# A change to a kernel

A Trainium2 kernel in raw Bass for eight cores. Each change is traced through the code before it is run; then its result is given, and at the end why.

## The inputs

From the reference program:

~~~python
D_MODEL = 4096
BATCH = 4
SEQ = 2048
DEPTH = 1
DEC_BATCH = 128
DEC_SEQ = 1
E_A = D_MODEL // 2
CHUNK_A = 128
A_GROUPS = 16
A_GROUP_DIM = E_A // A_GROUPS
E_B = D_MODEL // 2
B_HEAD_DIM = 128
B_HEADS = E_B // B_HEAD_DIM
CHUNK_B = 64
COL_U = 0
COL_V = COL_U + E_A
COL_ZA = COL_V + E_A
COL_Q = COL_ZA + E_A
COL_F = COL_Q + E_B
COL_I = COL_F + E_B
COL_ZB = COL_I + E_B
COL_GA = COL_ZB + E_B
COL_GB = COL_GA + D_MODEL
N_COLS = COL_GB + D_MODEL
EPS = 1e-6
def setup_inputs(seed: int = 0) -> dict:
    key = jax.random.key(seed)
    ks = jax.random.split(key, 20)
    f32 = jnp.float32
    nrm = lambda k, shape, s: jax.random.normal(k, shape, f32) * s
    return {
        'x_prompt': nrm(ks[0], (BATCH, SEQ, D_MODEL), 1.0),
        'x_sample': nrm(ks[1], (DEC_BATCH, DEC_SEQ, D_MODEL), 1.0),
        'state_hgrn': nrm(ks[2], (DEPTH, DEC_BATCH, B_HEADS, B_HEAD_DIM, B_HEAD_DIM), 0.5),
        'lb_logits': nrm(ks[3], (DEPTH + 1, E_B), 1.0),
        'g_pre': 1.0 + nrm(ks[4], (DEPTH, D_MODEL), 0.05),
        'w_in': nrm(ks[5], (DEPTH, D_MODEL, N_COLS), D_MODEL ** -0.5),
        'ln_g': 1.0 + nrm(ks[6], (DEPTH, E_A), 0.05),
        'ln_b': nrm(ks[7], (DEPTH, E_A), 0.02),
        'w_s': nrm(ks[8], (DEPTH, A_GROUPS, CHUNK_A, CHUNK_A), CHUNK_A ** -0.5),
        'b_s': 1.0 + nrm(ks[9], (DEPTH, A_GROUPS, CHUNK_A), 0.1),
        'g_onorm': 1.0 + nrm(ks[10], (DEPTH, E_B), 0.05),
        'w_pa': nrm(ks[11], (DEPTH, E_A, D_MODEL), E_A ** -0.5),
        'w_pb': nrm(ks[12], (DEPTH, E_B, D_MODEL), E_B ** -0.5),
        'w_o': nrm(ks[13], (DEPTH, D_MODEL, D_MODEL), D_MODEL ** -0.5),
        'g_post': 1.0 + nrm(ks[14], (DEPTH, D_MODEL), 0.05),
    }
~~~

## The kernel

This version passes the check below. Parts that the changes do not touch are left out, as marked.

~~~python
import contextlib
import numpy as np
import concourse.bass as bass
import concourse.mybir as mybir
from concourse.bass_utils import run_bass_kernel_spmd
F32 = mybir.dt.float32
BF16 = mybir.dt.bfloat16
AF = mybir.ActivationFunctionType
ALU = mybir.AluOpType
EPS = 1e-6
D = 4096
KC = D // 128
E = D // 2
H = E // 128
NP = 512
NS = 16
NPASS = 2
NCORES = 8
NT = NP + NS
NB = NP // 128
NCH = NP // 64
# ... lines 22 to 26 left out
NTP = (NT, NP)
# ... lines 28 to 31 left out
NPACK = KC + 5 * H
SEMS = (
    "const_in pack_in const_ok const_act "
    "x_g0 x_g1 x_g2 x_g3 x_g4 x_g5 x_g6 x_g7 x_in0 x_in1 x_in2 x_in3 x_in4 x_in5 x_in6 x_in7 x_in8 x_sq x_acc x_r x_ev "
    "yst0 yst1 yst2 yst3 yst4 yst5 yst6 yst7 yin0 yin1 yin2 yin3 xin0 xin1 xin2 xin3 gpi0 gpi1 po "
# ... lines 37 to 43 stand in the diff
class Counts:
    def __init__(self):
        self.total = {}
        self.reached = {}
    def begin(self):
        self.total = {}
    def up(self, sem, key, by=1):
        self.total[sem] = self.total.get(sem, 0) + by
        self.reached[sem, key] = self.total[sem]
        return by
    def at(self, sem, key):
        return self.reached.get((sem, key), 1)
# ... lines 56 to 65 left out
        for cp in range(D // 256):
# ... lines 67 to 72 left out
MAIN0 = NPASS * H
# ... lines 74 to 81 left out
def build_program(cnt):
    nc = bass.Bass("TRN2", target_bir_lowering=False)
    cnt.begin()
    up, at = cnt.up, cnt.at
    def din(name, shape):
        return nc.dram_tensor(name, list(shape), F32, kind="ExternalInput").ap()
    def dout(name, shape):
        return nc.dram_tensor(name, list(shape), F32, kind="ExternalOutput").ap()
    xp_d = din("xp", [NTOK, D])
    xTp_d = din("xTp", [NPASS, KC, 128, NP])
    xTm_d = [din("xTm%d" % p, [KC, 128, NTP[p]]) for p in range(NPASS)]
    xs_d = din("xs", [NSAMP, D])
    st_d = din("st", [NSAMP, H, 128, 128])
    w_d = {name: din(name, [n, 128, kcn * WB]) for name, (n, kcn) in W_SHAPES.items()}
    lng_d = din("ln_g", [E])
    lnb_d = din("ln_b", [E])
    ws_d = din("w_sT", [128, H * 128])
    bs_d = din("b_s", [H, 128])
    gpost_d = din("g_post", [D])
    c_pack_d = din("c_pack", [128, NPACK])
# ... lines 102 to 114 stand in the diff
        return es.enter_context(nc.sbuf_tensor(name, list(shape), dt))
    BSET_B = 8 * NT * 4 + 4 * NP * 2 + 2 * NB * 128 * 2 + 128 * 4 + NS * 128 * 4 + NCH * 128 * 2 + 128 * 4
    R2_B = BSET_B
    R1_B = KC * NT * 2 + 2 * H * NT * 2
    R3_B = max(KC * NT * 2, BSET_B, 2 * D * 4)
    R1 = sb("R1", [128, R1_B // 4], F32)
    R2 = sb("R2", [128, R2_B // 4], F32)
    R3 = sb("R3", [128, R3_B // 4], F32)
    WS = [sb("WS%d" % i, [128, KC, WB], BF16) for i in range(NWS)]
    Sf = sb("Sf", [128, H, 128], F32)
    pack = sb("pack", [128, NPACK], F32)
    identb = sb("identb", [128, 128], BF16)
# ... lines 127 to 133 stand in the diff
    Rsm = sb("Rsm", [NS, H, NS], BF16)
    small = sb("small", [128, 160], F32)
    ssq = sb("ssq", [128, (NB + 1) * (D // 256)], F32)
    junkO = sb("junkO", [128, 256], BF16)
    epsb = sb("epsb", [128, 1], F32)
    mhalf = sb("mhalf", [128, 1], F32)
    gpreT = pack[:, 0:KC]
    lbT, lb1T, gonT, bs0, w00 = [pack[:, KC + H * i:KC + H * (i + 1)] for i in range(5)]
    ps = es.enter_context(nc.psum_tensor("ps", [128, 8, 512], F32))
    S = {n: es.enter_context(nc.semaphore(n)) for n in SEMS}
    def view(R, off, shape, dt, parts=128):
        n = int(np.prod(shape[1:]))
        nbytes = n * (2 if dt == BF16 else 4)
        assert off % 4 == 0 and nbytes % 4 == 0
        ap = R[0:parts, off // 4:(off + nbytes) // 4]
        if dt != F32:
            ap = ap.bitcast(dt)
        if len(shape) == 3:
            ap = ap.rearrange("p (a b) -> p a b", a=shape[1])
        return ap
    YA0 = KC * NT * 2
    XT = [view(R1, 0, [128, KC, NP], BF16), view(R1, YA0, [128, KC, NP], BF16)]
    XT += [view(R1, 0, [128, KC, NTP[p]], BF16) for p in range(NPASS)]
    YA = [view(R1, YA0, [128, H, NTP[p]], BF16) for p in range(NPASS)]
    YB = [view(R1, YA0 + H * NT * 2, [128, H, NTP[p]], BF16) for p in range(NPASS)]
    g_tm = view(R1, YA0, [128, NB, E], F32)
    y_tm = view(R1, 0, [128, NB, D], F32)
    MERGED = [view(R3, 0, [128, KC, NTP[p]], BF16) for p in range(NPASS)]
    lng_b = view(R3, 0, [128, E], F32)
    lnb_b = view(R3, E * 4, [128, E], F32)
    bsb = view(R3, 2 * E * 4, [128, H, 128], F32)
    gs = view(R3, 2 * E * 4 + H * 128 * 4, [NS, E], F32, parts=NS)
    vn_bf = view(R2, 0, [128, NB, E], BF16)
# ... lines 167 to 173 stand in the diff
            self.A = []
            for i in range(8):
                self.A.append(view(R, o, [128, nt], F32))
                o += NT * 4
            bf = []
# ... lines 179 to 196 left out
    SIN0 = 8 * NT * 4 + 4 * NP * 2 + 2 * NB * 128 * 2 + 128 * 4
# ... lines 198 to 200 left out
    class XPrep:
        def __init__(self, xi):
# ... lines 203 to 216 left out
            else:
                at0 = lambda i: view(R1, YA0 + NT * 4 * i, [128, self.n], F32)
# ... lines 219 to 221 left out
    XP = [XPrep(xi) for xi in range(2 * NPASS)]
    mst = view(R1, YA0 + 24576, [128, NP], F32)
    mstT = view(R1, YA0 + 26624, [128, 128], F32)
    init = view(R1, YA0 + 30720, [128, 256], F32)
    identf, trif = init[:, 0:128], view(R3, NT * 4 * 5, [128, 128], F32)
    def x_steps(step):
# ... lines 228 to 238 stand in the diff
        return SETS[width(n)][n % 2]
    def width(n):
        return NP if n < MAIN0 else NTP[(n - MAIN0) // H]
    def samples(n):
        return width(n) > NP
    def halves(ap2d):
        return ap2d.rearrange("p (a b) -> p a b", a=2)
    BK_D0, BK_D1, BK_ATT, BK_O = 4, 5, 6, 7
# ... lines 247 to 250 left out
    def tensor_program(pe):
# ... lines 252 to 281 left out
        def fm_matmul(nfm, key, W, c0, src, kcn, by="act_ev"):
            b = fm_banks(nfm, key, by)
            hw = src.shape[2] // 2
            for kc in range(kcn):
                for hf in range(2):
                    mm = pe.matmul(ps[:, b + hf, 0:hw], W[:, kc, c0:c0 + 128], src[:, kc, hf * hw:(hf + 1) * hw],
                                   start=kc == 0, stop=kc == kcn - 1)
            mm.then_inc(S["proj"], up("proj", key))
        def tm_matmul(b, key, src, col0, rows, W, c0, cols):
            for kc in range(KC):
                mm = pe.matmul(ps[0:rows, b, 0:cols], src[:, kc, col0:col0 + rows], W[:, kc, c0:c0 + cols],
                               start=kc == 0, stop=kc == KC - 1)
            mm.then_inc(S["proj"], up("proj", key))
        def row_factors(xi, pairs):
# ... lines 296 to 298 left out
            for hf in range(2):
                mm = pe.matmul(ps[:, b + hf, 0:half], onesf[:], XP[xi].acc[:, hf * half:(hf + 1) * half], start=True, stop=True)
            mm.then_inc(S["proj"], up("proj", ("R", xi)))
        def proj_i(n, W, c0, src):
            for j in range(NB):
                key = ("I", n, j)
                b = value_bank(key) if n < MAIN0 else tm_bank(4, key)
                tm_matmul(b, key, src, j * 128, 128, W, c0, 128)
            if samples(n):
                key = ("I", n, NB)
                tm_matmul(tm_bank(4, key), key, src, NP, NS, W, c0, 128)
# ... lines 310 to 321 stand in the diff
            tr.then_inc(S["kt"], up("kt", n))
        def state_matmuls(n):
            T = set_of(n)
            pe.wait_ge(S["ktm"], at("ktm", n))
            pe.wait_ge(S["act_ev"], at("act_ev", ("I", n, NB - 1)))
            for c in range(NCH):
                j, half = c // 2, c % 2
                pr = slice(64 * half, 64 * half + 64)
                mm = pe.matmul(ps[:, BK_D0 + half, j * 128:(j + 1) * 128], T.kdec_tm[pr, j, :], T.i_tm[pr, j, :],
                               start=True, stop=True)
            mm.then_inc(S["stm"], up("stm", n))
        def prefix_state(n):
            T = set_of(n)
            pe.wait_ge(S["ktm"], at("ktm", n))
            pe.wait_ge(S["act_ev"], at("act_ev", ("I", n, NB - 1)))
            if n >= 2:
                pe.wait_ge(S["stt"], at("stt", (n - 2, NCH - 1)))
            for j in range(NB):
                mm = pe.matmul(ps[:, state_bank(n), 0:128], T.kdec_tm[:, j, :], T.i_tm[:, j, :], start=j == 0, stop=j == NB - 1)
            mm.then_inc(S["stm"], up("stm", n))
        def prefix_phase(p):
# ... lines 343 to 348 left out
            def first_unit():
                W = wait_weights(0)
# ... lines 351 to 353 left out
                for kc in range(KC):
                    pe.wait_ge(S["x_ev"], at("x_ev", (0, kc)))
                    for hf in range(2):
                        mm = pe.matmul(ps[:, BK_D0 + hf, 0:hw], W[:, kc, 0:128], XT[0][:, kc, hf * hw:(hf + 1) * hw],
# ... lines 358 to 360 left out
                    for j in range(NB):
                        mm = pe.matmul(ps[:, banks[j], 0:128], XT[0][:, kc, j * 128:(j + 1) * 128], W[:, kc, 128:256],
# ... lines 363 to 382 left out
        def a_phase(p):
# ... lines 384 to 386 left out
            for blk in range(E // 256):
                W = wait_weights(V_BLK(p, blk))
                for j in range(TILES[p]):
                    rows = 128 if j < NB else NS
                    tm_matmul(tm_bank(4, ("V", p, blk, j)), ("V", p, blk, j), xT, j * 128, rows, W, 0, 256)
            for gp in range(H // 2):
                W = wait_weights(U_BLK(p, gp))
                for gg in range(2):
                    fm_matmul(2, ("U", p, gp * 2 + gg), W, gg * 128, xT, KC)
                W = wait_weights(ZA_BLK(p, gp))
                for gg in range(2):
                    fm_matmul(2, ("ZA", p, gp * 2 + gg), W, gg * 128, xT, KC)
                if gp == 0:
# ... lines 400 to 403 left out
                    if p > 0:
                        pe.wait_ge(S["on"], at("on", MAIN0 + p * H - 1))
                for gg in range(2):
                    g = gp * 2 + gg
                    if g > 0:
                        pe.wait_ge(S["mxa"], at("mxa", (p, g - 1)))
                        if p == 0:
                            pe.wait_ge(S["mxb"], at("mxb", (p, g - 1)))
                    for j in range(NB):
                        mm = pe.matmul(ps[:, BK_ATT, j * 128:(j + 1) * 128], vn_bf[:, j, g * 128:(g + 1) * 128], wmT[:, g, :],
                                       start=True, stop=True)
                    mm.then_inc(S["mix"], up("mix", (p, g)))
                    if p == 0:
                        mm = pe.matmul(ps[:, BK_D0, 0:NS], vns_bf[:, g * 128:(g + 1) * 128], Rsm[:, g, :], start=True, stop=True)
                        mm.then_inc(S["mixs"], up("mixs", (p, g)))
        def b_phase(p):
            xT = XT[NPASS + p]
            hw = NTP[p] // 2
            def unit(h):
                return MAIN0 + p * H + h
            def proj(h):
                W = wait_weights(IQ_BLK(p, h))
                proj_i(unit(h), W, 0, xT)
            def proj_q(h):
                fm_matmul(2, ("Q", unit(h)), WS[IQ_BLK(p, h) % NWS], 128, xT, KC)
            def gate(h):
# ... lines 430 to 451 stand in the diff
                b = fm_banks(2, ("N", n))
                pe.wait_ge(S["sqs"], at("sqs", (n, 1 if samples(n) else 0)))
                for hf in range(2):
                    mm = pe.matmul(ps[:, b + hf, 0:hw], onesf[:], T.A[2][:, hf * hw:(hf + 1) * hw], start=True, stop=True)
                mm.then_inc(S["proj"], up("proj", ("N", n)))
            def scores(h):
                n = unit(h)
                T = set_of(n)
                pe.wait_ge(S["kb"], at("kb", n))
                pe.wait_ge(S["qb"], at("qb", n))
                if h > 0:
                    pe.wait_ge(S["on"], at("on", n - 1))
                else:
                    pe.wait_ge(S["mxa"], at("mxa", (p, H - 1)))
                for j in range(NB):
                    cs = slice(j * 128, (j + 1) * 128)
                    mm = pe.matmul(ps[:, BK_ATT, cs], T.kb[:, cs], T.qb[:, cs], start=True, stop=True)
                mm.then_inc(S["att"], up("att", n))
            def outputs(h):
# ... lines 471 to 473 left out
                if h > 0:
                    pe.wait_ge(S["on"], at("on", n - 1))
                pe.wait_ge(S["sb"], at("sb", n))
                for c in range(NCH):
# ... lines 478 to 486 left out
                    mm = pe.matmul(ps[:, BK_O, c * 64:(c + 1) * 64], sbc, T.qb[:, c * 64:(c + 1) * 64],
                                   start=False, stop=c % 2 == 1)
                mm.then_inc(S["o_mm"], up("o_mm", n))
                if not samples(n):
                    return
                pe.wait_ge(S["snew"], at("snew", (n, NS - 1)))
                pe.wait_ge(S["act_ev"], at("act_ev", ("Q", n)))
                for s in range(NS):
                    mm = pe.matmul(ps[:, BK_ATT, s:s + 1], T.Sin[:, s, :], T.A[0][:, NP + s:NP + s + 1], start=True, stop=True)
                mm.then_inc(S["oq_mm"], up("oq_mm", n))
            proj(0)
# ... lines 498 to 511 stand in the diff
                scores(h)
                state_matmuls(unit(h))
                if h + 1 < H:
                    gate(h + 1)
                outputs(h)
            norm_sums(H - 1)
        def m_phase(p):
            for k in range(4, 8):
                emptied[k] = (("on", MAIN0 + p * H + H - 1),)
            for cp in range(D // 256):
                for k, (src, kcn, name) in enumerate(((XT[NPASS + p], KC, "GA"), (YA[p], H, "PA"), (XT[NPASS + p], KC, "GB"), (YB[p], H, "PB"))):
                    W = wait_weights(M_BLK(p, cp, k))
                    if cp == 0 and name == "PA":
                        pe.wait_ge(S["ya"], at("ya", (p, H - 1)))
                    if cp == 0 and name == "PB":
                        pe.wait_ge(S["yb"], at("yb", MAIN0 + p * H + H - 1))
                    for cc in range(2):
                        fm_matmul(4, (name, p, cp * 2 + cc), W, cc * 128, src, kcn, "dve_ev" if name[0] == "P" else "act_ev")
        def o_phase(p):
            pe.wait_ge(S["mg"], at("mg", (p, KC - 1)))
            for blk in range(D // 256):
                W = wait_weights(O_BLK(p, blk))
# ... lines 534 to 547 left out
    def scalar_program(act):
# ... lines 549 to 561 left out
        def x_factors(xi):
# ... lines 563 to 570 left out
            act.wait_ge(S["act_ev"], at("act_ev", ("R", xi)))
            act.activation(out=X.r, in_=X.r, func=AF.Exp, scale=-0.5).then_inc(S["x_r"], up("x_r", xi))
        def values(n):
            T = set_of(n)
            for j in range(NB):
                key = ("I", n, j)
                act.wait_ge(S["proj"], at("proj", key))
                act.activation(out=T.i_tm[:, j, :], in_=ps[:, group_at[key], 0:128], func=AF.Copy).then_inc(
                    S["act_ev"], up("act_ev", key))
# ... lines 580 to 585 stand in the diff
            T = set_of(n)
            key = ("F", n)
            b = group_at[key]
            act.wait_ge(S["proj"], at("proj", key))
            if n >= 2:
                act.wait_ge(S["kg"], at("kg", n - 2))
            if n >= MAIN0 + 2:
                act.wait_ge(S["on"], at("on", n - 2))
                act.wait_ge(S["nex"], at("nex", n - 2))
            act.activation(out=halves(T.A[1]), in_=ps[:, b:b + 2, 0:width(n) // 2], func=AF.Sigmoid).then_inc(
                S["act_ev"], up("act_ev", key))
            act.wait_ge(S["act_ev"], at("act_ev", key))
            if n >= 2:
                act.wait_ge(S["scan"], at("scan", n - 2))
            act.activation(out=T.A[2], in_=T.A[1], func=AF.Ln, scale=omlT[:, h:h + 1], bias=lbT[:, h:h + 1]).then_inc(
                S["ln"], up("ln", n))
        def forget_prefix(n):
# ... lines 603 to 605 left out
            if n >= 2:
                act.wait_ge(S["stt"], at("stt", (n - 2, NCH - 1)))
                act.wait_ge(S["kdec"], at("kdec", n - 2))
            act.activation(out=T.A[6][:, 0:NP], in_=T.A[3][:, 0:NP], func=AF.Exp, scale=-1.0, bias=last).then_inc(
# ... lines 610 to 646 left out
        def a_phase(p):
            AA = AAP[p]
            hw = NTP[p] // 2
            for blk in range(E // 256):
                cs = slice(blk * 256, (blk + 1) * 256)
                for j in range(TILES[p]):
                    key = ("V", p, blk, j)
                    rows = 128 if j < NB else NS
                    dst = g_tm[:, j, cs] if j < NB else gs[:, cs]
# ... lines 656 to 679 left out
        def b_phase(p):
            def unit(h):
                return MAIN0 + p * H + h
# ... lines 683 to 704 left out
            def sample_decay(h):
                n = unit(h)
                T = set_of(n)
                act.wait_ge(S["sin%d" % (n % 2)], at("sin%d" % (n % 2), n))
                act.wait_ge(S["fg"], at("fg", n))
                for s in range(NS):
                    act.activation(out=T.Sin[:, s, :], in_=T.Sin[:, s, :], func=AF.Identity,
                                   scale=T.A[1][:, NP + s:NP + s + 1]).then_inc(S["sdec"], up("sdec", (n, s)))
            def norm(h):
# ... lines 714 to 722 left out
                act.wait_ge(S["nln"], at("nln", n))
                act.activation(out=T.A[3], in_=T.A[3], func=AF.Exp, scale=-0.5).then_inc(S["nex"], up("nex", n))
            def states(h):
                n = unit(h)
                T = set_of(n)
                for c in range(NCH - 1):
                    act.wait_ge(S["stt"], at("stt", (n, c)))
                    act.activation(out=T.Sball[:, c, :], in_=T.Sg[:, :] if c % 2 == 0 else Sf[:, h, :], func=AF.Copy).then_inc(
                        S["sball"], up("sball", (n, c)))
            def squares(h):
                n = unit(h)
                T = set_of(n)
                act.wait_ge(S["o_mm"], at("o_mm", n))
                act.activation(out=T.A[2][:, 0:NP], in_=ps[:, BK_O, 0:NP], func=AF.Square).then_inc(S["sqs"], up("sqs", (n, 0)))
                if not samples(n):
                    return
                act.wait_ge(S["oq_mm"], at("oq_mm", n))
                act.activation(out=T.A[2][:, NP:NT], in_=ps[:, BK_ATT, 0:NS], func=AF.Square).then_inc(S["sqs"], up("sqs", (n, 1)))
            def first_state(h):
                n = unit(h)
                act.wait_ge(S["stt"], at("stt", (n - H, NCH - 1)))
                if n >= MAIN0 + 2:
                    act.wait_ge(S["o_mm"], at("o_mm", n - 2))
                act.activation(out=set_of(n).Sb0, in_=Sf[:, h, :], func=AF.Copy).then_inc(S["sb"], up("sb", n))
            act.wait_ge(S["ya"], at("ya", (p, H - 1)))
            act.wait_ge(S["v_out"], at("v_out", (p, "all")))
            values(unit(0))
            query(0)
# ... lines 751 to 758 stand in the diff
                    norm(h - 1)
                kdec_rows(unit(h))
# ... lines 761 to 766 stand in the diff
            norm(H - 1)
        def m_phase(p):
            act.wait_ge(S["yb"], at("yb", MAIN0 + p * H + H - 1))
            for cp in range(D // 256):
                for name, m0 in (("GA", 0), ("GB", 2)):
                    for cc in range(2):
                        c = cp * 2 + cc
# ... lines 774 to 778 left out
                        act.activation(out=halves(MMP[p][m0 + cc]), in_=ps[:, b:b + 2, 0:NTP[p] // 2], func=AF.Sigmoid).then_inc(
                            S["act_ev"], up("act_ev", key))
        def o_phase(p):
            nblk = D // 256
            act.wait_ge(S["mg"], at("mg", (p, KC - 1)))
            for blk in range(nblk):
                cs = slice(blk * 256, (blk + 1) * 256)
                for j in range(TILES[p]):
                    key = ("O", p, blk, j)
                    rows = 128 if j < NB else NS
                    act.wait_ge(S["proj"], at("proj", key))
                    if blk + j > 0:
                        before = (blk, j - 1) if j else (blk - 1, TILES[p] - 1)
                        act.wait_ge(S["act_ev"], at("act_ev", ("O", p) + before))
                    act.activation(out=junkO[0:rows, :], in_=ps[0:rows, group_at[key], 0:256], func=AF.Square,
                                   accum_out=ssq[0:rows, j * nblk + blk: j * nblk + blk + 1]).then_inc(
# ... lines 795 to 819 left out
    def vector_program(dve):
# ... lines 821 to 883 left out
        def forget_a(n, h):
            T = set_of(n)
            A = T.A
# ... lines 887 to 898 left out
        def forget_prefix(n, h):
            T = set_of(n)
            A = T.A
# ... lines 902 to 921 left out
        def forget_b(n):
            T = set_of(n)
            A = T.A
# ... lines 925 to 934 left out
            if n >= MAIN0 + 2:
                dve.wait_ge(S["o_mm"], at("o_mm", n - 2))
            dve.tensor_copy(out=T.kb[:], in_=A[6][:, 0:NP]).then_inc(S["kb"], up("kb", n))
            dve.wait_ge(S["act_ev"], at("act_ev", ("Q", n)))
            dve.tensor_tensor(out=T.qb[:], in0=A[0][:, 0:NP], in1=A[5][:, 0:NP], op=ALU.mult).then_inc(S["qb"], up("qb", n))
        def state_chain(n, h):
            T = set_of(n)
            dve.wait_ge(S["stm"], at("stm", n))
            if n >= MAIN0 + 2:
                dve.wait_ge(S["sball"], at("sball", (n - 2, NCH - 2)))
            dve.wait_ge(S["sb"], at("sb", n))
            for c in range(NCH):
                j, half = c // 2, c % 2
                src, dst = (Sf[:, h, :], T.Sg[:, :]) if half == 0 else (T.Sg[:, :], Sf[:, h, :])
                if c > 0:
                    dve.wait_ge(S["stt"], at("stt", (n, c - 1)))
                if c > 1:
                    dve.wait_ge(S["sball"], at("sball", (n, c - 2)))
                dve.scalar_tensor_tensor(out=dst, in0=src, scalar=T.A[5][:, c * 64 + 63: c * 64 + 64],
                                         in1=ps[:, BK_D0 + half, j * 128:(j + 1) * 128], op0=ALU.mult, op1=ALU.add).then_inc(
                    S["stt"], up("stt", (n, c)))
# ... lines 956 to 958 left out
                if h + 1 < H:
                    forget_prefix(PREFIX_BLK(p, h + 1), h + 1)
                x_pieces(p + 1, h)
                prefix_sum(PREFIX_BLK(p, h), h)
# ... lines 963 to 972 stand in the diff
            for k in range(E // 512):
                for j in range(TILES[p]):
                    rows = 128 if j < NB else NS
                    G = g_tm[:, j, :] if j < NB else gs[:, :]
                    c0 = 8 + 24 * j + 6 * k
                    dve.wait_ge(S["act_ev"], at("act_ev", ("V", p, 2 * k + 1, j)))
                    dve.bn_stats(out=small[0:rows, c0:c0 + 6], in_=G[:, k * 512:(k + 1) * 512]).then_inc(
                        S["bn"], up("bn", (p, k, j)))
            dve.wait_ge(S["lnc_in"], at("lnc_in", (p, "all")))
            for j in range(TILES[p]):
                rows = 128 if j < NB else NS
                m0 = 128 + 4 * j
                dve.wait_ge(S["bn"], at("bn", (p, E // 512 - 1, j)))
                dve.bn_aggr(out=small[0:rows, m0:m0 + 2], in_=small[0:rows, 8 + 24 * j:32 + 24 * j]).then_inc(
                    S["mv"], up("mv", (p, j)))
            for j in range(TILES[p]):
                rows = 128 if j < NB else NS
# ... lines 990 to 993 left out
                dve.scalar_tensor_tensor(out=G, in0=G, scalar=small[0:rows, m0:m0 + 1], in1=lng_b[0:rows, :],
                                         op0=ALU.subtract, op1=ALU.mult).then_inc(S["nrm"], up("nrm", (p, j)))
                dve.wait_ge(S["nrm"], at("nrm", (p, j)))
                dve.wait_ge(S["rs"], at("rs", (p, j, 1)))
                dve.scalar_tensor_tensor(out=G if kept else vn_bf[:, j, :], in0=G, scalar=small[0:rows, m0 + 1:m0 + 2],
                                         in1=lnb_b[0:rows, :], op0=ALU.mult, op1=ALU.add).then_inc(S["lnb"], up("lnb", (p, j)))
            for g in range(H):
# ... lines 1001 to 1007 left out
                dve.tensor_tensor(out=AA[gg][:, 0:NP].rearrange("p (j t) -> p j t", t=128),
                                  in0=ps[:, BK_ATT, 0:NP].rearrange("p (j t) -> p j t", t=128),
                                  in1=bsb[:, g, :].unsqueeze(1).broadcast_to([128, NB, 128]), op=ALU.add).then_inc(
                    S["mxa"], up("mxa", (p, g)))
                if p == 0:
                    dve.wait_ge(S["mixs"], at("mixs", (p, g)))
                    dve.tensor_scalar(out=AA[gg][:, NP:NT], in0=ps[:, BK_D0, 0:NS], scalar1=bs0[:, g:g + 1], scalar2=None,
                                      op0=ALU.add).then_inc(S["mxb"], up("mxb", (p, g)))
                    dve.wait_ge(S["mxb"], at("mxb", (p, g)))
                dve.wait_ge(S["mxa"], at("mxa", (p, g)))
                dve.wait_ge(S["act_ev"], at("act_ev", ("U", p, g)))
                dve.tensor_tensor(out=AA[2 + gg], in0=AA[2 + gg], in1=AA[gg], op=ALU.mult).then_inc(S["ya1"], up("ya1", (p, g)))
                dve.wait_ge(S["ya1"], at("ya1", (p, g)))
                dve.wait_ge(S["act_ev"], at("act_ev", ("ZA", p, g)))
                dve.tensor_tensor(out=ya[:, g, :], in0=AA[2 + gg], in1=AA[4 + gg], op=ALU.mult).then_inc(S["ya"], up("ya", (p, g)))
        def b_phase(p):
            def unit(h):
                return MAIN0 + p * H + h
# ... lines 1026 to 1042 stand in the diff
                A = T.A
                dve.wait_ge(S["nex"], at("nex", n))
                dve.wait_ge(S["qb"], at("qb", n))
                last = dve.tensor_tensor(out=A[6][:, 0:NP], in0=ps[:, BK_O, 0:NP], in1=A[3][:, 0:NP], op=ALU.mult)
                if samples(n):
                    last = dve.tensor_tensor(out=A[6][:, NP:NT], in0=ps[:, BK_ATT, 0:NS], in1=A[3][:, NP:NT], op=ALU.mult)
                last.then_inc(S["on"], up("on", n))
                dve.wait_ge(S["on"], at("on", n))
                dve.wait_ge(S["act_ev"], at("act_ev", ("ZB", n)))
                dve.scalar_tensor_tensor(out=YB[p][:, h, :], in0=A[6], scalar=gonT[:, h:h + 1], in1=A[4], op0=ALU.mult,
                                         op1=ALU.mult).then_inc(S["yb"], up("yb", n))
            def score_mask(h):
                n = unit(h)
                T = set_of(n)
                dve.wait_ge(S["att"], at("att", n))
                dve.tensor_tensor(out=T.att_sb.rearrange("p (j t) -> p j t", t=128), in0=ps[:, BK_ATT, 0:NP].rearrange("p (j t) -> p j t", t=128),
                                  in1=maskT[:].unsqueeze(1).broadcast_to([128, NB, 128]), op=ALU.mult).then_inc(
# ... lines 1060 to 1073 stand in the diff
        def m_phase(p):
            MM, merged = MMP[p], MERGED[p]
            if p == 0:
                for q in range(2):
                    dve.wait_ge(S["so%d" % q], at("so%d" % q, MAIN0 + p * H + H - 2 + q))
            for cp in range(D // 256):
                for name, m0 in (("PA", 0), ("PB", 2)):
                    for cc in range(2):
                        c = cp * 2 + cc
                        key = (name, p, c)
                        b = group_at[key]
                        dve.wait_ge(S["proj"], at("proj", key))
                        dve.wait_ge(S["act_ev"], at("act_ev", ("G" + name[1], p, c)))
                        dve.tensor_tensor(out=halves(MM[m0 + cc]), in0=ps[:, b:b + 2, 0:NTP[p] // 2], in1=halves(MM[m0 + cc]),
                                          op=ALU.mult).then_inc(S["dve_ev"], up("dve_ev", key))
                        if name == "PB":
# ... lines 1090 to 1098 stand in the diff
            for blk in range(nblk):
                cs = slice(blk * 256, (blk + 1) * 256)
                for j in range(TILES[p]):
                    key = ("O", p, blk, j)
                    rows = 128 if j < NB else NS
                    i = blk * (NB + 1) + j
                    dst = ystage[i % 8][0:rows, :] if p < NPASS - 1 else y_tm[:, j, cs]
# ... lines 1106 to 1108 left out
                    dve.wait_ge(S["act_ev"], at("act_ev", key))
                    dve.tensor_tensor(out=dst, in0=ps[0:rows, group_at[key], 0:256], in1=gpost_b[0:rows, cs],
                                      op=ALU.mult).then_inc(S["oev"], up("oev", key))
# ... lines 1112 to 1114 left out
            dve.wait_ge(S["act_ev"], at("act_ev", ("O", p, nblk - 1, TILES[p] - 1)))
            dve.tensor_reduce(out=sc, in_=ssq[:, :].rearrange("p (j b) -> p j b", b=nblk), axis=mybir.AxisListType.X,
                              op=ALU.add).then_inc(S["ored"], up("ored", p))
            dve.wait_ge(S["ored"], at("ored", p))
            dve.tensor_scalar(out=sc, in0=sc, scalar1=1.0 / D, scalar2=EPS, op0=ALU.mult, op1=ALU.add).then_inc(
# ... lines 1120 to 1125 left out
            for i, (j, q) in enumerate(LAST):
                Y = y_tm[:, j, q * PW:(q + 1) * PW]
# ... lines 1128 to 1140 left out
    def gpsimd_program(pool):
        nxt = [0]
        def load_weights(upto):
            while nxt[0] < len(blocks) and nxt[0] <= upto + NWS:
                i = nxt[0]
                nxt[0] += 1
                kcn, src = blocks[i]
# ... lines 1148 to 1168 left out
        def layer_norm(p):
            for j in range(TILES[p]):
                rows = 128 if j < NB else NS
                rs = small[0:rows, 129 + 4 * j:130 + 4 * j]
                pool.wait_ge(S["mv"], at("mv", (p, j)))
                pool.tensor_scalar(out=rs, in0=rs, scalar1=1.0, scalar2=EPS, op0=ALU.mult, op1=ALU.add).then_inc(
                    S["rs"], up("rs", (p, j, 0)))
                pool.wait_ge(S["rs"], at("rs", (p, j, 0)))
                pool.tensor_tensor(out=rs, in0=rs, in1=mhalf[0:rows, 0:1], op=ALU.pow).then_inc(S["rs"], up("rs", (p, j, 1)))
# ... lines 1178 to 1184 left out
    def sync_program(sp):
        def const(out, in_):
            sp.dma_start(out=out, in_=in_).then_inc(S["const_in"], up("const_in", "all", 16))
        def setup():
            sp.dma_start(out=pack[:], in_=c_pack_d).then_inc(S["pack_in"], up("pack_in", 0, 16))
            x_first()
# ... lines 1191 to 1197 stand in the diff
                    S["x_g%d" % g], up("x_g%d" % g, 0, 16))
        def x_loads(xi, step):
            X = XP[xi]
            stats, scale = x_steps(step)
            for i in stats + [KC + k for k in scale]:
# ... lines 1203 to 1209 left out
                src = xTp_d[xi, k] if xi < NPASS else xTm_d[xi - NPASS][k]
                by = "x_in%d" % (i % NXS)
                sp.dma_start(out=X.slot[i % NXS], in_=src).then_inc(S[by], up(by, (xi, i), 16))
# ... lines 1213 to 1216 left out
            for h in range(H):
                x_loads(p + 1, h + 1)
        def last_pass_output(p):
            def place(i):
                j, q = POST[i]
# ... lines 1222 to 1247 stand in the diff
                for n in (MAIN0 - 2, MAIN0 - 1):
                    sp.wait_ge(S["stt"], at("stt", (n, NCH - 1)))
            else:
                sp.wait_ge(S["proj"], at("proj", ("O", p - 1, D // 256 - 1, NB)))
            for out, in_ in ((lng_b[:], lng_d.partition_broadcast(128)), (lnb_b[:], lnb_d.partition_broadcast(128)),
                             (bsb[:], bs_d.rearrange("g t -> (g t)").partition_broadcast(128))):
# ... lines 1254 to 1256 left out
                sp.dma_start(out=vp_d[:, :], in_=g_tm[:, NB - 1, :]).then_inc(S["v_out"], up("v_out", (p, "all"), 16))
            else:
                sp.wait_ge(S["lnb"], at("lnb", (p, NB)))
                sp.dma_start(out=vs_d, in_=gs[:, :]).then_inc(S["v_out"], up("v_out", (p, "all"), 16))
        def b_phase(p):
# ... lines 1262 to 1267 stand in the diff
                by, gone = "sin%d" % (n % 2), "so%d" % (n % 2)
                if h >= 2:
                    sp.wait_ge(S[gone], at(gone, n - 2))
                    sp.wait_ge(S["oq_mm"], at("oq_mm", n - 2))
                sp.dma_start(out=set_of(n).Sin[:], in_=st_d[:, h].rearrange("s d e -> d s e")).then_inc(
                    S[by], up(by, n, 16))
            def store_state(h):
                n = unit(h)
                by = "so%d" % (n % 2)
                sp.wait_ge(S["snew"], at("snew", (n, NS - 1)))
                sp.dma_start(out=ss_d[:, h].rearrange("s d e -> d s e"), in_=set_of(n).Sin[:]).then_inc(
# ... lines 1279 to 1301 stand in the diff
                return
            def load_x(i):
                j, q = LAST[i]
                sp.dma_start(out=oX[i % 12], in_=xp_d[p * NP + j * 128: p * NP + (j + 1) * 128, q * PW:(q + 1) * PW]).then_inc(
                    S["xq%d" % (i % 12)], up("xq%d" % (i % 12), i, 16))
# ... lines 1307 to 1311 left out
            for i, (j, q) in enumerate(LAST):
                sp.wait_ge(S["oadd"], at("oadd", ("last", i)))
                sp.dma_start(out=yp_d[p * NP + j * 128: p * NP + (j + 1) * 128, q * PW:(q + 1) * PW],
                             in_=y_tm[:, j, q * PW:(q + 1) * PW]).then_inc(S["yo%d" % (i % 4)], up("yo%d" % (i % 4), "last", 16))
# ... lines 1316 to 1325 left out
        for q in range(4):
            sp.wait_ge(S["yo%d" % q], at("yo%d" % q, "last"))
        for q in range(2):
            n = MAIN0 + H - 2 + q
            sp.wait_ge(S["so%d" % (n % 2)], at("so%d" % (n % 2), n))
        sp.wait_ge(S["spout"], at("spout", 0))
# ... lines 1332 to 1349 left out
    es.close()
    return nc
def _consts():
    s = np.arange(128)[:, None]
    t = np.arange(128)[None, :]
# ... lines 1355 to 1364 stand in the diff
    return np.ascontiguousarray(np.concatenate(
        [cols(g_pre), cols(lb_logits[0]), cols(lb_logits[1]), cols(g_onorm), rows(b_s[:, 0]),
         rows(w_s[:, 0, 0])], axis=1), dtype=np.float32)
def _blocked(w, starts):
    kcn = w.shape[0] // 128
    w3 = w.reshape(kcn, 128, w.shape[1])
    out = np.empty((len(starts), 128, kcn, WB), np.float32)
# ... lines 1372 to 1379 left out
    return dict(w_fi=_blocked(w_in, pairs(cF, cI)), w_v=_blocked(w_in, runs(cV, E)), w_u=_blocked(w_in, runs(cU, E)),
                w_za=_blocked(w_in, runs(cZA, E)), w_iq=_blocked(w_in, pairs(cI, cQ)), w_fz=_blocked(w_in, pairs(cF, cZB)),
                w_ga=_blocked(w_in, runs(cGA, D)), w_gb=_blocked(w_in, runs(cGB, D)), w_pa=_blocked(w_pa, runs(0, D)),
                w_pb=_blocked(w_pb, runs(0, D)), w_o=_blocked(w_o, runs(0, D)))
# ... lines 1384 to 1425 left out
    sp = np.stack([R[2 * b + 1]["sp"] for b in range(B)])[None]
# ... lines 1427 to 1431 left out
~~~

## The check

Each version is built for the chip and then run in the instruction-level simulator with its race detector on. The run must end, and the outputs must be finite and agree with the reference within bounds. A version can fail by a data race, a semaphore race, a deadlock, NaN or inf, wrong values, a read of memory that it has not written, or a refusal by the build. The simulator fills memory that was never written with NaN and refuses most reads of bytes that still belong to an earlier tile.

## Change 1, to the kernel above

~~~diff
--- before.py
+++ after.py
@@ -37,7 +37,7 @@
     "ws_in0 ws_in1 ws_in2 proj act_ev dve_ev "
     "wm_in wm_ok "
     "ln expp expn expd scan fg kg kn kdec kb qb kt ktm att attm stm stt sball "
-    "sin0 sin1 sdec sel snew o_mm oq_mm sb sqs nln nex on yb so0 so1 spout "
+    "sin0 sin1 sdec irow ibin snew o_mm oq_mm sb sqs nln nex on yb so0 so1 spout "
     "lnc_in bn mv rs nrm lnb vcopy v_out mix mixs mxa mxb ya1 ya "
     "mg1 mg gp_in ored osc ort orc oy xq0 xq1 xq2 xq3 xq4 xq5 xq6 xq7 xq8 xq9 xq10 xq11 oev oadd yo0 yo1 yo2 yo3"
 ).split()
@@ -102,13 +102,13 @@
     c_init_d = din("c_init", [128, 256])
     c_mask01_d = din("c_mask01", [128, NP])
     c_maskT_d = din("c_maskT", [128, 128])
-    c_sel_d = din("c_sel", [NS, NS * 128])
     yp_d = dout("yp", [NTOK, D])
     ys_d = dout("ys", [NSAMP, D])
     sp_d = dout("sp", [H, 128, 128])
     ss_d = dout("ss", [NSAMP, H, 128, 128])
     vp_d = dout("vp", [128, E])
     vs_d = dout("vs", [NSAMP, E])
+    irow_d = nc.dram_tensor("irow", [H, NS, 128], F32, kind="Internal").ap()
     yg_d = nc.dram_tensor("yg", [NT, D], F32, kind="Internal").ap()
     es = contextlib.ExitStack()
     def sb(name, shape, dt):
@@ -127,7 +127,7 @@
     mask01 = sb("mask01", [128, NP], BF16)
     maskT = sb("maskT", [128, 128], BF16)
     onesf = sb("onesf", [128, 128], F32)
-    sel = sb("sel", [NS, NS * 128], F32)
+    ib = sb("ib", [128, NS, 128], F32)
     omlT = sb("omlT", [128, H], F32)
     nomlT = sb("nomlT", [128, H], F32)
     wmT = sb("wmT", [128, H, 128], BF16)
@@ -167,7 +167,7 @@
     vns_bf = view(R2, NB * E * 2, [NS, E], BF16, parts=NS)
     AAP = [[view(R2, NB * E * 2 + E * 2 + i * NT * 4, [128, NTP[p]], F32) for i in range(6)] for p in range(NPASS)]
     MMP = [[view(R2, i * NT * 4, [128, NTP[p]], F32) for i in range(4)] for p in range(NPASS)]
-    gpost_b = view(R2, 0, [128, D], F32)
+    gpost_b = view(R2, 4 * NT * 4, [128, D], F32)
     class HeadSet:
         def __init__(self, R, nt):
             o = 0
@@ -228,11 +228,12 @@
         stats = [k for k in range(6 * step - 6, 6 * step) if k < KC] if 1 <= step < 7 else []
         scale = [k for k in range(6 * (step - 8), 6 * (step - 8) + 6) if k < KC] if 8 <= step < 14 else []
         return stats, scale
-    ystage = [view(R2, 20480 + 1024 * i, [128, 256], F32) for i in range(8)]
+    ystage = [view(R2, 4 * NT * 4 + D * 4 + 1024 * i, [128, 256], F32) for i in range(8)]
     PW = 1024
-    pY = [view(R2, 4 * NT * 4 + 4 * PW * i, [128, PW], F32) for i in range(3)]
-    pX = [view(R2, 4 * NT * 4 + 12 * PW + 4 * PW * i, [128, PW], F32) for i in range(3)]
-    oX = [view(R2, D * 4 + 4 * PW * i, [128, PW], F32) for i in range(4)] + [view(R3, 4 * PW * i, [128, PW], F32) for i in range(8)]
+    pY = [view(R2, SIN0 + 4 * PW * i, [128, PW], F32) for i in range(2)]
+    pX = [view(R3, SIN0 + 4 * PW * i, [128, PW], F32) for i in range(2)]
+    oX = [view(R2, off, [128, PW], F32) for off in (4 * NT * 4 + D * 4, 4 * NT * 4 + D * 4 + 4 * PW, 0, 4 * PW)]
+    oX += [view(R3, 4 * PW * i, [128, PW], F32) for i in range(8)]
     POST = [(j, q) for j in range(NB + 1) for q in range(D // PW)]
     LAST = [(j, q) for j in range(NB) for q in range(D // PW)]
     def set_of(n):
@@ -310,12 +311,12 @@
         def kdec_transposes(n):
             T = set_of(n)
             pe.wait_ge(S["kdec"], at("kdec", n))
-            if n > MAIN0:
+            if n >= MAIN0:
                 pe.wait_ge(S["stt"], at("stt", (n - 1, NCH - 1)))
+                if n == MAIN0:
+                    pe.wait_ge(S["mxb"], at("mxb", (0, H - 1)))
             elif n > 0:
                 pe.wait_ge(S["ktm"], at("ktm", n - 1))
-            if samples(n):
-                pe.wait_ge(S["snew"], at("snew", (n, NS - 1)))
             for j in range(NB):
                 tr = pe.transpose(ps[:, BK_D0, j * 64:(j + 1) * 64].bitcast(BF16)[:, 0:128],
                                   T.kdec[:, j * 128:(j + 1) * 128], identb[:])
@@ -430,22 +431,6 @@
                 W = wait_weights(FZ_BLK(p, h))
                 fm_matmul(2, ("F", unit(h)), W, 0, xT, KC)
                 fm_matmul(2, ("ZB", unit(h)), W, 128, xT, KC)
-            def sample_rows(h, r):
-                n = unit(h)
-                T = set_of(n)
-                pe.wait_ge(S["act_ev"], at("act_ev", ("I", n, NB)))
-                if r == 0:
-                    pe.wait_ge(S["stt"], at("stt", (n - 1, NCH - 1)))
-                    if h == 0:
-                        pe.wait_ge(S["mxb"], at("mxb", (p, H - 1)))
-                else:
-                    pe.wait_ge(S["snew"], at("snew", (n, 7)))
-                for g in range(2):
-                    for s in range(4):
-                        k = 8 * r + g * 4 + s
-                        mm = pe.matmul(ps[:, BK_D0 + g, s * 128:(s + 1) * 128], sel[:, k * 128:(k + 1) * 128],
-                                       T.i_s[:, :], start=True, stop=True)
-                    mm.then_inc(S["sel"], up("sel", (n, 2 * r + g)))
             def norm_sums(h):
                 n = unit(h)
                 T = set_of(n)
@@ -498,14 +483,10 @@
             proj_q(0)
             gate(0)
             for h in range(H):
-                if samples(unit(h)):
-                    sample_rows(h, 0)
                 if h + 1 < H:
                     proj(h + 1)
                 if h > 0:
                     norm_sums(h - 1)
-                if samples(unit(h)):
-                    sample_rows(h, 1)
                 kdec_transposes(unit(h))
                 if h + 1 < H:
                     proj_q(h + 1)
@@ -580,6 +561,8 @@
             if samples(n):
                 key = ("I", n, NB)
                 act.wait_ge(S["proj"], at("proj", key))
+                if n >= MAIN0 + 2:
+                    act.wait_ge(S["irow"], at("irow", n - 2))
                 act.activation(out=T.i_s[:, :], in_=ps[0:NS, group_at[key], 0:128], func=AF.Copy).then_inc(
                     S["act_ev"], up("act_ev", key))
         def forget_a(n, h):
@@ -751,8 +734,6 @@
             gate(0)
             for h in range(H):
                 first_state(h)
-                if samples(unit(h)):
-                    sample_decay(h)
                 if h + 1 < H:
                     values(unit(h + 1))
                 if h > 0:
@@ -761,6 +742,8 @@
                 if h + 1 < H:
                     query(h + 1)
                 states(h)
+                if samples(unit(h)):
+                    sample_decay(h)
                 if h + 1 < H:
                     gate(h + 1)
                 squares(h)
@@ -963,10 +946,10 @@
         def last_pass_rows(p, i):
             j, q = POST[i]
             rows = 128 if j < NB else NS
-            Y = pY[i % 3][0:rows, :]
-            dve.wait_ge(S["yin%d" % (i % 3)], at("yin%d" % (i % 3), (p, i)))
-            dve.wait_ge(S["xin%d" % (i % 3)], at("xin%d" % (i % 3), (p, i)))
-            dve.scalar_tensor_tensor(out=Y, in0=Y, scalar=small[0:rows, j:j + 1], in1=pX[i % 3][0:rows, :],
+            Y = pY[i % 2][0:rows, :]
+            dve.wait_ge(S["yin%d" % (i % 2)], at("yin%d" % (i % 2), (p, i)))
+            dve.wait_ge(S["xin%d" % (i % 2)], at("xin%d" % (i % 2), (p, i)))
+            dve.scalar_tensor_tensor(out=Y, in0=Y, scalar=small[0:rows, j:j + 1], in1=pX[i % 2][0:rows, :],
                                      op0=ALU.mult, op1=ALU.add).then_inc(S["oadd"], up("oadd", (p, i)))
         def a_phase(p):
             AA, ya = AAP[p], YA[p]
@@ -1026,17 +1009,15 @@
             def gate(h):
                 forget_a(unit(h), h)
                 forget_b(unit(h))
-            def sample_states(h, r):
+            def sample_states(h):
                 n = unit(h)
                 T = set_of(n)
                 dve.wait_ge(S["kg"], at("kg", n))
-                for s in range(8 * r, 8 * r + 8):
-                    if s % 4 == 0:
-                        dve.wait_ge(S["sel"], at("sel", (n, s // 4)))
+                dve.wait_ge(S["ibin"], at("ibin", n))
+                for s in range(NS):
                     dve.wait_ge(S["sdec"], at("sdec", (n, s)))
-                    dve.scalar_tensor_tensor(out=T.Sin[:, s, :], in0=ps[:, BK_D0 + (s // 4) % 2, (s % 4) * 128:(s % 4 + 1) * 128],
-                                             scalar=T.A[7][:, NP + s:NP + s + 1], in1=T.Sin[:, s, :],
-                                             op0=ALU.mult, op1=ALU.add).then_inc(S["snew"], up("snew", (n, s)))
+                    dve.scalar_tensor_tensor(out=T.Sin[:, s, :], in0=ib[:, s, :], scalar=T.A[7][:, NP + s:NP + s + 1],
+                                             in1=T.Sin[:, s, :], op0=ALU.mult, op1=ALU.add).then_inc(S["snew"], up("snew", (n, s)))
             def norm(h):
                 n = unit(h)
                 T = set_of(n)
@@ -1060,14 +1041,16 @@
                     S["attm"], up("attm", n))
             gate(0)
             for h in range(H):
-                if samples(unit(h)):
-                    sample_states(h, 0)
                 if h > 0:
                     norm(h - 1)
-                if samples(unit(h)):
-                    sample_states(h, 1)
                 score_mask(h)
                 state_chain(unit(h), h)
+                if samples(unit(h)):
+                    sample_states(h)
+                else:
+                    for i in (h, h + H):
+                        if i < len(POST):
+                            last_pass_rows(p - 1, i)
                 if h + 1 < H:
                     gate(h + 1)
             norm(H - 1)
@@ -1090,9 +1073,6 @@
                             dve.wait_ge(S["dve_ev"], at("dve_ev", key))
                             dve.tensor_tensor(out=merged[:, c, :], in0=MM[cc], in1=MM[2 + cc], op=ALU.add).then_inc(
                                 S["mg"], up("mg", (p, c)))
-                        i = 2 * cp + cc
-                        if p > 0 and name == "PA" and i < len(POST):
-                            last_pass_rows(p - 1, i)
         def o_phase(p):
             nblk = D // 256
             dve.wait_ge(S["gp_in"], at("gp_in", p))
@@ -1191,7 +1171,6 @@
             const(init, c_init_d)
             const(mst, c_mask01_d)
             const(mstT, c_maskT_d)
-            const(sel[:], c_sel_d)
         def x_first():
             for g in range(KC // 4):
                 sp.dma_start(out=XP[0].groups[g], in_=xTp_d[0, 4 * g:4 * g + 4].rearrange("k p n -> p k n")).then_inc(
@@ -1222,26 +1201,27 @@
                 return j, slice(q * PW, (q + 1) * PW), 128 if j < NB else NS
             def load(i):
                 j, cs, rows = place(i)
-                if i >= 3:
-                    sp.wait_ge(S["yo%d" % (i % 3)], at("yo%d" % (i % 3), (p, i - 3)))
-                sp.dma_start(out=pY[i % 3][0:rows, :], in_=yg_d[j * 128:j * 128 + rows, cs]).then_inc(
-                    S["yin%d" % (i % 3)], up("yin%d" % (i % 3), (p, i), 16))
+                if i >= 2:
+                    sp.wait_ge(S["yo%d" % (i % 2)], at("yo%d" % (i % 2), (p, i - 2)))
+                sp.dma_start(out=pY[i % 2][0:rows, :], in_=yg_d[j * 128:j * 128 + rows, cs]).then_inc(
+                    S["yin%d" % (i % 2)], up("yin%d" % (i % 2), (p, i), 16))
                 src = xp_d[p * NP + j * 128: p * NP + (j + 1) * 128, cs] if j < NB else xs_d[:, cs]
-                sp.dma_start(out=pX[i % 3][0:rows, :], in_=src).then_inc(
-                    S["xin%d" % (i % 3)], up("xin%d" % (i % 3), (p, i), 16))
+                sp.dma_start(out=pX[i % 2][0:rows, :], in_=src).then_inc(
+                    S["xin%d" % (i % 2)], up("xin%d" % (i % 2), (p, i), 16))
             def store(i):
                 j, cs, rows = place(i)
                 dst = yp_d[p * NP + j * 128: p * NP + (j + 1) * 128, cs] if j < NB else ys_d[:, cs]
                 sp.wait_ge(S["oadd"], at("oadd", (p, i)))
-                sp.dma_start(out=dst, in_=pY[i % 3][0:rows, :]).then_inc(S["yo%d" % (i % 3)], up("yo%d" % (i % 3), (p, i), 16))
+                sp.dma_start(out=dst, in_=pY[i % 2][0:rows, :]).then_inc(S["yo%d" % (i % 2)], up("yo%d" % (i % 2), (p, i), 16))
             for k in range(8):
                 sp.wait_ge(S["yst%d" % k], at("yst%d" % k, (NB + 1) * (D // 256) - 8 + k))
             load(0)
-            load(1)
             for i in range(len(POST)):
-                if i + 2 < len(POST):
-                    load(i + 2)
+                if i + 1 < len(POST):
+                    load(i + 1)
                 store(i)
+            for i in range(len(POST) - 2, len(POST)):
+                sp.wait_ge(S["yo%d" % (i % 2)], at("yo%d" % (i % 2), (p, i)))
         def a_phase(p):
             sp.wait_ge(S["x_ev"], at("x_ev", (NPASS + p, KC - 1)))
             if p == 0:
@@ -1262,6 +1242,8 @@
             def unit(h):
                 return MAIN0 + p * H + h
             if p > 0:
+                sp.wait_ge(S["ya"], at("ya", (p, H - 1)))
+                last_pass_output(p - 1)
                 return
             def load_state(h):
                 n = unit(h)
@@ -1279,23 +1261,38 @@
                     S[by], up(by, n, 16))
             sp.wait_ge(S["ya"], at("ya", (p, H - 1)))
             sp.wait_ge(S["v_out"], at("v_out", (p, "all")))
+            def rows_out(h):
+                n = unit(h)
+                sp.wait_ge(S["act_ev"], at("act_ev", ("I", n, NB)))
+                sp.dma_start(out=irow_d[h], in_=set_of(n).i_s[:]).then_inc(S["irow"], up("irow", n, 16))
+            def rows_in(h):
+                n = unit(h)
+                sp.wait_ge(S["irow"], at("irow", n))
+                if h > 0:
+                    sp.wait_ge(S["snew"], at("snew", (n - 1, NS - 1)))
+                sp.dma_start(out=ib[:, :, :].rearrange("p s e -> p (s e)"),
+                             in_=irow_d[h].rearrange("s e -> (s e)").partition_broadcast(128)).then_inc(S["ibin"], up("ibin", n, 16))
             load_state(0)
+            rows_out(0)
+            rows_in(0)
             for h in range(H):
                 if h + 1 < H:
                     load_state(h + 1)
+                    rows_out(h + 1)
                 store_state(h)
+                if h + 1 < H:
+                    rows_in(h + 1)
         def m_phase(p):
-            if p > 0:
-                sp.wait_ge(S["yb"], at("yb", MAIN0 + p * H + H - 1))
-                last_pass_output(p - 1)
-                for i in range(len(POST) - 3, len(POST)):
-                    sp.wait_ge(S["yo%d" % (i % 3)], at("yo%d" % (i % 3), (p - 1, i)))
+            sp.wait_ge(S["yb"], at("yb", MAIN0 + p * H + H - 1))
+            if p == 0:
+                for q in range(2):
+                    sp.wait_ge(S["so%d" % q], at("so%d" % q, MAIN0 + p * H + H - 2 + q))
+            sp.dma_start(out=gpost_b[:], in_=gpost_d.partition_broadcast(128)).then_inc(S["gp_in"], up("gp_in", p, 16))
             if p == NPASS - 1:
                 sp.wait_ge(S["stt"], at("stt", (MAIN0 + p * H + H - 1, NCH - 1)))
                 sp.dma_start(out=sp_d.rearrange("h d e -> d h e"), in_=Sf[:]).then_inc(S["spout"], up("spout", 0, 16))
         def o_phase(p):
             sp.wait_ge(S["mg"], at("mg", (p, KC - 1)))
-            sp.dma_start(out=gpost_b[:], in_=gpost_d.partition_broadcast(128)).then_inc(S["gp_in"], up("gp_in", p, 16))
             if p < NPASS - 1:
                 for blk in range(D // 256):
                     x_loads(NPASS + p + 1, blk + 1)
@@ -1355,10 +1352,7 @@
     mask01 = np.ones((128, NP), np.float32)
     mask01[:, ::64] = 0.0
     blk = ((s // 64 == t // 64) & (s <= t)).astype(np.float32)
-    sel = np.zeros((NS, NS, 128), np.float32)
-    for j in range(NS):
-        sel[j, j, :] = 1.0
-    return dict(c_init=np.concatenate([s == t, s <= t], axis=1).astype(np.float32), c_mask01=mask01, c_maskT=blk, c_sel=sel.reshape(NS, NS * 128))
+    return dict(c_init=np.concatenate([s == t, s <= t], axis=1).astype(np.float32), c_mask01=mask01, c_maskT=blk)
 def _pack(lb_logits, g_pre, g_onorm, b_s, w_s):
     cols = lambda v: v.reshape(-1, 128).T
     rows = lambda v: np.broadcast_to(v[None, :], (128, H))
~~~

### Trace

1. The diff, hunk by hunk:
   - Semaphores: `sel` goes; `irow` and `ibin` come.
   - DRAM: `c_sel` goes; internal `irow` [16,16,128] comes.
   - SBUF: `sel` [16,2048] F32 becomes `ib` [128,16,128] F32.
   - `gpost_b` moves from R2+0 to R2+8448. `ystage`, `pY`, `pX` and `oX` move. The `pY`/`pX` rings shrink from 3 to 2.
   - Tensor: `kdec_transposes` takes different waits; `sample_rows` (banks 4 and 5) is deleted.
   - Scalar: `values` waits on `irow`; `sample_decay` moves after `states`.
   - Vector: `last_pass_rows` uses modulo 2 and moves from `m_phase` into `b_phase`; `sample_states` reads `ib` in one go.
   - Sync: `sel` load removed; `last_pass_output` uses modulo 2 and moves into `b_phase(1)`; `rows_out`/`rows_in` added; the `gpost_b` load moves to `m_phase`.
   - Host: `c_sel` removed.

2. Space and names. `sel` took 2048*4 = 8192 bytes per partition, and `ib` takes 16*128*4 = 8192, so there is no growth. The earlier version had both a semaphore and an SBUF tensor called `sel`, so one name in two kinds is no new form. `c_sel` leaves both the declaration and `_consts`.

3. Layout. BSET_B = 16896+4096+2048+512+8192+2048+512 = 34304. SIN0 = 16896+4096+2048+512 = 23552. `gpost_b` covers 8448 to 24832, `ystage` 24832 to 33024, and `pY`/`pX` 23552 to 31744. The R2 `oX` slots cover 24832 to 33024 and 0 to 8192. All fit in 34304. MMP ends at 4*2112 = 8448, so an early `gpost_b` load does not touch it.

4. Does `gpost_b` land on live head data? The load in `m_phase` follows `sp.wait_ge(S["yb"], ...)` for the last head, and for p=0 also both `so` waits. `yb` follows `on`, which follows the output matmuls and the squares. For p=1, `last_pass_output` now ends with waits on its final two `yo` values, so the `pY` stores that overlap bytes 23552 to 24832 have finished. This closes.

5. The PSUM waits that went with `sample_rows`: `stt` of n-1, `mxb` for h = 0, the `("I", n, NB)` evacuation, and `snew`. At n=32, `kdec_transposes` now waits for `stt` of unit 31 and for `mxb` (0,15), the last vector read of bank 4 by the mixing. For n=33 it waits for `stt` (32,7), the last read of banks 4 and 5. Vector no longer reads these banks for the samples, so `snew` is not needed there. `outputs` keeps its own `snew` wait. `state_matmuls` writes bank 5 later on the same queue. Closed by `if n >= MAIN0: pe.wait_ge(S["stt"], ...)`.

6. The `irow` path in pass 0:
   - Unit 32: `rows_out(0)` waits for the `i_s` evacuation and raises `irow` to 16. `rows_in(0)` waits for 16, then raises `ibin` to 16.
   - h=0: `load_state(1)`, then `rows_out(1)` (`irow` 32), `store_state(0)` after `snew` of 32, then `rows_in(1)` after `irow` 32 and `snew` (32,15).
   - Middle, h=7: `rows_out(8)` is issued after `rows_in(7)` had waited for its `irow`, so one increment is in flight at a time. The Trainium skill says that two DMAs in flight on one semaphore can fill each other's count; here they do not overlap.
   - Last, h=15: only a store.
   - Overwriting `ib` waits for the vector reads through `snew`. Overwriting `i_s` two units later waits for `irow` of n-2. Shapes are [16,128] to [16,128], then 2048 contiguous values broadcast to 128 partitions, the form already used for `bs_d`.

7. Do the operands and cross-engine order in pass 0 hold? `in0=ib[:, s, :]` is SBUF F32, in the same quadrant as `Sin`, and holds row s on every partition, which is what the selector matmul produced. Scalar runs `states(h)`, then `sample_decay(h)`, then `gate(h+1)`. Vector runs `state_chain(h)`, `sample_states(h)`, `gate(h+1)`. `sample_states` needs `sdec`, which needs `sin` and `fg`; `states` needs only `stt`. Neither needs `gate(h+1)`. Tensor reaches `outputs(h)` after `gate(h+1)`, whose banks scalar empties after `sample_decay`. No cycle appears. `load_state(h+1)` waits for `oq_mm` of unit n-1, from an earlier iteration. The second writer of A[1] and A[7] is hidden in part, and nothing printed writes them in the moved interval.

8. The buffers of `last_pass_output(0)` in `b_phase(1)`. AAP covers 20480 to 33152 in R2, and `bsb` covers 16384 to 24576 in R3; both overlap the new rings. Their last readers come before `ya` (1,15), and `sp.wait_ge(S["ya"], ...)` precedes the loads. Pass 1 has width 512, so `Sin` is unused. Closed.

9. Question: does the order in which vector consumes the pieces fit a ring of 2? Vector in `b_phase(1)` runs `for i in (h, h + H)` with H = 16. `POST` has (NB+1)*(D//PW) = 5*4 = 20 entries. The consumption order is therefore 0, 16, 1, 17, 2, 18, 3, 19, 4, ..., 15. Sync issues load 0, then load 1, store 0, load 2, store 1, in rising order.

10. By hand, h=0:
    - i=0: `yin0` and `xin0` reach 16; vector adds and raises `oadd` to 1.
    - i=16, immediately next: vector waits for `yin0` at `("yin0", (0,16))`. On `yin0` come pieces 0, 2, ..., 16, the ninth increment, so the value is 9*16 = 144. `samples` is false for all of pass 1, so this branch is taken.
    - Sync: load 1 is issued; store 0 passes; load 2 waits for `yo0` of piece 0 and goes out, giving `yin0` = 32. Then `store(1)` waits for `oadd` of (0,1). In vector order that is the third increment, value 3, raised only at h=1.
    - Vector is still in h=0 waiting for 144, and sync cannot pass `store(1)`.

11. Can another instruction break this? Only `load` increments `yin0`, and all loads sit on the sync queue behind `store(1)`. Vector instructions run in the order written, and the Trainium skill describes the VectorE queue as strict FIFO. `Counts.at` falls back to 1 only for a key never recorded; `(0,16)` is recorded by `load(16)`. If a build pass used 1 for it, that would concern unresolved counts; the recorded counts make it 144. Scalar then stops for lack of vector's `gate(1)`, and tensor with it.

12. Remaining place: the old code put `i = 2 * cp + cc` in rising order, which suited the ring. The new pairing suits only a ring holding pieces 0 and 16 together. The final `yo` waits sit beyond the stop.

13. Weighing: pass 0 shows no fault in the printed lines. The riskiest new accesses there are `ib` and `i_s`, closed by `snew` and `irow`. In pass 1, vector at h=0 waits for piece 16 while sync waits for piece 1 from the same vector queue; this holds on every schedule. The forecast is a deadlock in `b_phase(1)`.

Verdict before the run: it deadlocks (chance of passing: 3 in 100).

### Result

The version deadlocked.

~~~text
DeadlockException: Deadlock detected!
simulate(): machine quiescent with 5 timeline(s) still parked — deadlock:
  Core 0: SP waits for DVE, DVE waits for SP.
  Core 0: SP is stuck at I-54683 (EventSemaphore, just before kernel.py:1215): oadd (Sem222) is 1 and must be >= 3. DVE I-52217 (TensorScalarPtr, kernel.py:952) would add 1, but comes 2 instructions after I-52215, where DVE is stuck; 34 more instructions would add to it.
  Core 0: DVE is stuck at I-52215 (EventSemaphore, just before kernel.py:952): yin0 (Sem133) is 32 and must be >= 144. SP I-54691 (DMACopy, kernel.py:1206) would add 16, but comes 8 instructions after I-54683, where SP is stuck; 7 more instructions would add to it.
  Core 0: ACT is stuck at I-47663 (EventSemaphore, just after kernel.py:685): scan (Sem156) is 49 and must be >= 50. DVE I-52221 (TensorScalarPtr, kernel.py:875) would add 1, but comes 6 instructions after I-52215, where DVE is stuck; 14 more instructions would add to it.
  Core 0: PE is stuck at I-30617 (EventSemaphore, just before kernel.py:440): act_ev (Sem148) is 602 and must be >= 605. ACT I-47676 (Activation, kernel.py:559) would add 1, but comes 13 instructions after I-47663, where ACT is stuck; 241 more instructions would add to it.
  Core 0: PL is stuck at I-53878 (EventSemaphore, just before kernel.py:1131): proj (Sem147) is 670 and must be >= 672. PE I-30621 (Matmult, kernel.py:440) would add 1, but comes 4 instructions after I-30617, where PE is stuck; 301 more instructions would add to it.
~~~

## Trying a fix

Steps 9 and 10 hold: DVE wants `yin0` at 144, the count of piece 16, and it stands at 32; SP's `store(1)` wants `oadd` at 3 and it is 1. The repair must make vector take pieces 0 to 19 in rising order, because a ring of 2 allows no other.

~~~diff
--- before.py
+++ after.py
@@ -1049,7 +1049,6 @@
                     sample_states(h)
                 else:
-                    for i in (h, h + H):
-                        if i < len(POST):
-                            last_pass_rows(p - 1, i)
+                    for i in range(h * len(POST) // H, (h + 1) * len(POST) // H):
+                        last_pass_rows(p - 1, i)
                 if h + 1 < H:
                     gate(h + 1)
~~~

The ranges give one piece per head and two at h = 3, 7, 11 and 15, so all 20 occur once, rising, and `oadd` of piece i is its (i+1)th increment. `load(i + 1)` precedes `store(i)`, which suits two slots. What remains is what the stop hid: `gpost_b` over R2 in pass 1, `merged` over `pX` in R3, and the moved `oX` slots. The printed waits on `yb`, `yo` and `mg` cover them; left-out lines keep some doubt. Chance of passing: 86 in 100.

The patched version passed the check.

The run confirms that the rising order ends the deadlock and that nothing hidden behind it fails the check; the patched version was not run on a chip. The patch cures the fault, adds no wait and gives up only the pairing of pieces. "a ring of 2 allows no other" is false: 1, 0, 3, 2 and so on would not deadlock either (not run), since `load(i + 1)` precedes `store(i)`. No other printed place needs mending.

## Why change 1 failed

Both queues wait in program order, so a consumer may ask only for pieces whose loads are not queued behind a store that its own later work must release. The rule is in the code: `load` and `store` share the sync queue. The old `i = 2 * cp + cc` kept vector in the rising order of the loads and stores. A chip would hang too (not run); the Trainium skill names unsatisfiable semaphore waits as a usual cause of hangs.

The trace in hindsight. Steps 9 and 10 decided it. Step 11 is false in "all loads sit on the sync queue behind `store(1)`": loads 0, 1 and 2 are ahead of it, as step 10 itself has it. Eight `yin0` loads remain, the even pieces 4 to 18, which matches the message's one plus 7 more.

Step 12 is false in "suits only a ring holding pieces 0 and 16 together": with rising loads and stores, pieces 1 to 16 must be held before `store(1)`. Sixteen slots, with loads issued that far ahead, would do, with piece 16 in the slot that piece 0 had left.

The result settles step 11's doubt about the recorded count, since the wait is for 144. Step 7 rests partly on hidden lines, and step 8 on the unprinted layout of the head sets; the patched version's pass found no fault there.

To carry over. When work fed through a small ring moves to another loop, list the consumer's piece order by hand against the loader's and storer's, and compare each wait's count with the loads that can be issued before the consumer's next signal.
